# A change to a kernel

A Trainium2 kernel in Tile. Each change is traced through the code before it is run; then its result is given, and at the end why.

## The inputs

From the reference program:

~~~python
D_MODEL = 2048
BATCH = 1
SEQ = 512
DEPTH = 1
PLE_DIM = 256
SG_HEADS = 4
SG_HEAD_DIM = 128
SG_WIDTH = SG_HEADS * SG_HEAD_DIM
SG_CHUNK = 128
SC_GROUPS = 4
SC_GROUP_DIM = 128
SC_WIDTH = SC_GROUPS * SC_GROUP_DIM
SC_KERNEL = 3
GDN_HEADS = 8
GDN_HEAD_DIM = 128
GDN_WIDTH = GDN_HEADS * GDN_HEAD_DIM
GDN_CONV = 4
GDN_CHUNK = 64
MIX_WIDTH = SG_WIDTH + SC_WIDTH + GDN_WIDTH
D_FF = 4 * D_MODEL
EPS = 1e-6
IN_SIZES = (2 * SG_WIDTH, 3 * SC_WIDTH, 3 * GDN_WIDTH, GDN_WIDTH, GDN_HEADS, GDN_HEADS)
IN_COLS = int(sum(IN_SIZES))
IN_SPLITS = [int(s) for s in np.cumsum(IN_SIZES)[:-1]]
kernel_name = "hybrid_sgu_shortconv_gdn_block"
_first_inputs = setup_inputs
_narrow_inputs = setup_inputs
~~~

The reference program's inputs, by name, type and shape:

~~~text
x: float32 [1, 512, 2048]
p: float32 [1, 1, 512, 256]
norm_mix: float32 [1, 2048]
w_in: float32 [1, 2048, 6672]
sg_ln_g: float32 [1, 512]
sg_ln_b: float32 [1, 512]
sg_w: float32 [1, 4, 128, 128]
sg_b: float32 [1, 4, 128]
sc_conv: float32 [1, 3, 512]
gdn_conv: float32 [1, 4, 3072]
gdn_a_log: float32 [1, 8]
gdn_dt_bias: float32 [1, 8]
gdn_norm: float32 [1, 128]
out_norm_a: float32 [1, 512]
out_norm_b: float32 [1, 512]
w_o: float32 [1, 2048, 2048]
norm_ffn: float32 [1, 2048]
w_ff1: float32 [1, 2048, 8192]
w_ff2: float32 [1, 8192, 2048]
norm_ple: float32 [1, 2048]
w_ple_gate: float32 [1, 2048, 2048]
w_ple_proj: float32 [1, 256, 2048]
norm_final: float32 [2048]
~~~

## The kernel

This version passes the check below. Parts that the changes do not touch are left out, as marked.

~~~python
from contextlib import ExitStack
import numpy as np
import concourse.bass as bass
import concourse.tile as tile
from concourse import mybir
from concourse.masks import make_identity
from concourse._compat import with_exitstack
F32 = mybir.dt.float32
F32R = mybir.dt.float32r
BF16 = mybir.dt.bfloat16
U8 = mybir.dt.uint8
AF = mybir.ActivationFunctionType
ALU = mybir.AluOpType
AX = mybir.AxisListType
PSUM = bass.MemoryType.PSUM
P = 128
S = 512
NT = S // P
D = 2048
KD = D // P
DFF = 8192
H = 8
EPS = 1e-6
SG0, SC0, QKV0, Z0, AB0 = 0, 1024, 2560, 5632, 6656
NLEV = 7
WAIT = 16
# ... lines 27 to 35 stand in the diff
    j = np.arange(P)[None, :]
    low = np.zeros((P, P), np.float32)
    for l in range(NLEV):
        b = 1 << l
        low[((i // (2 * b)) == (j // (2 * b))) & ((i & b) != 0) & ((j & b) == 0)] = l + 1
    return low
@with_exitstack
def hybrid_block(ctx: ExitStack, tc: tile.TileContext, x, p, norm_mix, w_in, sg_ln_g, sg_ln_b, sg_w,
                 sg_b, sc_conv, gdn_conv, gdn_a_log, gdn_dt_bias, gdn_norm, out_norm_a, out_norm_b,
                 w_o, norm_ffn, w_ff1, w_ff2, norm_ple, w_ple_gate, w_ple_proj, norm_final,
                 lev_masks, out):
    nc = tc.nc
    x, p = x[0], p[0, 0]
    norm_mix, w_in, sg_ln_g, sg_ln_b, sg_w, sg_b = (a[0] for a in (norm_mix, w_in, sg_ln_g, sg_ln_b, sg_w, sg_b))
    sc_conv, gdn_conv = sc_conv[0], gdn_conv[0]
    w_o, w_ff1, w_ff2, w_ple_gate, w_ple_proj = (a[0] for a in (w_o, w_ff1, w_ff2, w_ple_gate, w_ple_proj))
    out = out[0]
    const = ctx.enter_context(tc.tile_pool(name="const", bufs=1))
# ... lines 54 to 60 stand in the diff
    sgctx = ExitStack()
    uvp = sgctx.enter_context(tc.tile_pool(name="uvp", bufs=1))
    uvg = uvp.tile([P, NT, 1024], F32, name="uvg")
    xctx = ExitStack()
    xp = xctx.enter_context(tc.tile_pool(name="xp", bufs=1))
    xt = [xp.tile([P, D], F32, name=f"x{tt}") for tt in range(NT)]
    gm = xp.tile([P, D], F32, name="gm")
    junk = xp.tile([P, D], BF16, name="junk")
    rh, rl = (r2.tile([P, KD, 256], F32R, name="r2") for _ in range(2))
    first = [(512, 240), (AB0, 16)]
    raw0 = uvg.rearrange("q a (b c) -> q (a b) c", c=256)
    nc.sync.dma_start(gm[:1], norm_mix.unsqueeze(0))
    for tt in range(NT):
        nc.sync.dma_start(xt[tt], x[tt * P:(tt + 1) * P])
        ks = slice(4 * tt, 4 * tt + 4)
        o = 0
        for c0, c in first:
            nc.sync.dma_start(raw0[:, ks, o:o + c],
                              w_in[4 * tt * P:(4 * tt + 4) * P, c0:c0 + c].rearrange("(a q) c -> q a c", q=P))
            o += c
    ident = const.tile([P, P], F32, name="ident")
    make_identity(nc, ident)
# ... lines 83 to 93 left out
    nc.scalar.activation(warm, eps, AF.Square)
# ... lines 95 to 104 left out
    for nm, src in (("gcw", gdn_conv.rearrange("j (g q) -> (j g) q", q=P)),
                    ("scw", sc_conv.rearrange("j (g q) -> (j g) q", q=P)),
                    ("ona", out_norm_a.rearrange("o (g q) -> (o g) q", q=P)),
                    ("onb", out_norm_b.rearrange("o (g q) -> (o g) q", q=P)),
                    ("gno", gdn_norm), ("sgb", sg_b)):
        n = src.shape[0]
        nc.scalar.dma_start(rows[r0:r0 + n], src)
        cols[nm] = (r0, n)
        r0 += n
    nrows = r0
    rows2 = gs.tile([2 * KD, P], F32, name="rows2")
    for i, src in enumerate((norm_ffn, norm_ple)):
        nc.scalar.dma_start(rows2[i * KD:(i + 1) * KD], src.rearrange("o (g q) -> (o g) q", q=P))
    alog = gs.tile([P, H], F32, name="alog")
    nc.scalar.dma_start(alog, gdn_a_log.broadcast_to([P, H]))
    dtb = gs.tile([P, H], F32, name="dtb")
    nc.scalar.dma_start(dtb, gdn_dt_bias.broadcast_to([P, H]))
    def rstd(dst, ssq, n, count):
        ms = small.tile([P, n], F32, name="rs_ms")
        nc.vector.tensor_scalar(ms, ssq, 1.0 / count, EPS, ALU.mult, ALU.add)
        nc.gpsimd.tensor_tensor(dst, ms, mhalf[:, :n], ALU.pow)
    def bc(ap, n):
# ... lines 127 to 152 stand in the diff
        o = 0
        for c0, c in segs:
            parts.append((lambda v, o=o, c=c: v[:, :, o:o + c],
                          wdram[k0 * P:(k0 + kc) * P, c0:c0 + c].rearrange("(a q) c -> q a c", q=P)))
            o += c
        return parts
    ahead = [0]
    bg = []
    def later(gen, wait=PUMP):
        bg.append([gen, wait])
    def step(entry):
        try:
            entry[1] = next(entry[0]) or PUMP
        except StopIteration:
            bg.remove(entry)
    def pump():
        for entry in list(bg):
            step(entry)
    def drain():
        while bg:
            pump()
    def tick():
        for entry in list(bg):
# ... lines 176 to 179 left out
        nc.tensor.matmul(ps, ah, bh, start=start, stop=False)
        nc.tensor.matmul(ps, ah, bl, start=False, stop=False)
        nc.tensor.matmul(ps, al, bh, start=False, stop=stop)
    def split(dh, dl, src, scale=None):
        if scale is None:
            nc.scalar.copy(dh, src)
            nc.vector.tensor_tensor(dl, src, dh.bitcast(F32), ALU.subtract)
        else:
            nc.scalar.activation(dh, src, AF.Copy, scale=scale)
            nc.vector.scalar_tensor_tensor(dl, src, scale, dh.bitcast(F32), ALU.mult, ALU.subtract)
    def transpose_split(pool, tag, src, th, tl, kt, tt):
        ps = pool.tile([P, 4, P], F32, name=tag)
        for q in range(4):
            nc.tensor.transpose(ps[:, q], src[:, q * P:(q + 1) * P], ident)
        split(th[:, kt:kt + 4, tt * P:(tt + 1) * P], tl[:, kt:kt + 4, tt * P:(tt + 1) * P], ps)
    pp = ctx
    pd = pp.enter_context(tc.tile_pool(name="pd", bufs=4, space=PSUM))
    pg = pp.enter_context(tc.tile_pool(name="pg", bufs=4, space=PSUM))
    XH = r1.tile([P, KD, S], F32R, name="XH")
    XL = r1.tile([P, KD, S], F32R, name="XL")
    def mix(k):
        return mixH[k // 8][:, k % 8], mixL[k // 8][:, k % 8]
    def token_major(wdram, segs, xh, xl, nk, psums, kc, order=None):
        n = sum(c for _, c in segs)
        order = order or range(0, nk, kc)
        for i, k0 in enumerate(order):
            wh, wl = wload((kc, n), seg_parts(wdram, segs, k0, kc))
            for a in range(kc):
                k = k0 + a
                for tt in range(NT):
                    ts = slice(tt * P, (tt + 1) * P)
                    mm3(psums[tt][:, :n], xh(k)[:, ts], xl(k)[:, ts], wh[:, a], wl[:, a],
                        i == 0 and a == 0, i == len(order) - 1 and a == kc - 1)
                    tick()
    def feature_major(src, nb, nk, kc, psums):
        for k0 in range(0, nk, kc):
            wh, wl = wload((kc, nb, P), src(k0, kc))
            for a in range(kc):
                k = k0 + a
                for b in range(nb):
                    ps = psums[b]
                    nc.tensor.matmul(ps, wh[:, a, b], XH[:, k], start=k == 0, stop=False)
                    nc.tensor.matmul(ps, wl[:, a, b], XH[:, k], start=False, stop=False)
                    nc.tensor.matmul(ps, wh[:, a, b], XL[:, k], start=False, stop=k == nk - 1)
                    tick()
    def col_blocks(w, cols):
        def src(k0, kc):
            return [(lambda v, b=b: v[:, :, b], w[k0 * P:(k0 + kc) * P, c:c + P].rearrange("(a q) c -> q a c", q=P))
                    for b, c in enumerate(cols)]
        return src
    ab = gs.tile([P, NT, 16], F32, name="ab")
    def gelu(tt, ps, segs):
        o = 0
        for c0, c in segs:
            nc.scalar.activation(uvg[:, tt, c0:c0 + c], ps[:, o:o + c], AF.Gelu_apprx_tanh)
            o += c
    for c in range(4):
        ps = pd.tile([P, 512], F32, name="d")
        nc.tensor.matmul(ps, ones[:1], gm[:1, c * 512:(c + 1) * 512], start=True, stop=True)
        nc.vector.tensor_copy(gm[:, c * 512:(c + 1) * 512], ps)
    for tt in range(NT):
        xv = xt[tt]
        ssq = small.tile([P, 1], F32, name="xssq")
        nc.scalar.activation(junk, xv, AF.Square, accum_out=ssq)
        rs = small.tile([P, 1], F32, name="xrs")
        rstd(rs, ssq, 1, D)
        for k in range(0, KD, 4):
            xs = xv[:, k * P:(k + 4) * P]
            nc.vector.scalar_tensor_tensor(xs, xs, rs, gm[:, k * P:(k + 4) * P], ALU.mult, ALU.mult)
        ks = slice(4 * tt, 4 * tt + 4)
        nc.scalar.copy(rh[:, ks], raw0[:, ks])
        nc.vector.tensor_tensor(rl[:, ks], raw0[:, ks], rh[:, ks].bitcast(F32), ALU.subtract)
        for k in range(0, KD, 4):
            transpose_split(pg, "g", xv[:, k * P:(k + 4) * P], XH, XL, k, tt)
    for tt in range(NT):
        ps = pd.tile([P, 512], F32, name="d")
        ts = slice(tt * P, (tt + 1) * P)
        for k in range(KD):
            mm3(ps[:, :256], XH[:, k, ts], XL[:, k, ts], rh[:, k], rl[:, k], k == 0, k == KD - 1)
# ... lines 259 to 261 left out
    ps = pg.tile([P, P], F32, name="g")
    nc.tensor.transpose(ps[:, :nrows], rows[:nrows], ident[:nrows, :nrows])
    ccol = gs.tile([P, P], F32, name="ccol")
    nc.vector.tensor_copy(ccol[:, :nrows], ps[:, :nrows])
    ps = pg.tile([P, P], F32, name="g")
    nc.tensor.transpose(ps[:, :2 * KD], rows2, ident[:2 * KD, :2 * KD])
    gcol = const.tile([P, 2 * KD], F32, name="gcol")
    nc.vector.tensor_copy(gcol, ps[:, :2 * KD])
    def cslice(nm):
        r0, n = cols[nm]
        return ccol[:, r0:r0 + n]
    ona, onb, gno, sgb = (cslice(nm) for nm in ("ona", "onb", "gno", "sgb"))
# ... lines 274 to 296 left out
    atd = [dram.tile([NT * (P + 1), P], F32, name=f"at{h}") for h in range(H)]
    td = [dram.tile([NT * (P + 1), P], F32, name=f"td{h}") for h in range(H)]
    nb = NT * P // BASE
    betad = dram.tile([S, H], F32, name="betad")
# ... lines 301 to 305 left out
    def prep():
        nc.vector.tensor_tensor(sp, av, mid(dtb, NT), ALU.add)
        nc.scalar.activation(t1, sp, AF.Abs)
        nc.scalar.activation(t1, t1, AF.Exp, scale=-1.0)
        nc.scalar.activation(t2, bv, AF.Exp, scale=-1.0)
        nc.scalar.activation(nea, alog, AF.Exp)
        nc.vector.tensor_scalar(t2, t2, 1.0, None, ALU.add)
# ... lines 313 to 315 left out
        nc.vector.tensor_scalar(t2, t1, 1.0, None, ALU.add)
        nc.scalar.activation(g, t2, AF.Ln)
        nc.vector.tensor_scalar(t2, t2, -1.0, None, ALU.add)
# ... lines 319 to 324 left out
        nc.vector.scalar_tensor_tensor(g, sp, 0.0, g, ALU.max, ALU.add)
        nc.vector.scalar_tensor_tensor(g, g, -1.0, mid(nea, NT), ALU.mult, ALU.mult)
        for _ in range(8):
            yield
        ps = pg.tile([P, 3, NT * H], F32, name="g")
# ... lines 330 to 335 left out
        nc.vector.tensor_tensor(gl, g, gh.bitcast(F32), ALU.subtract)
# ... lines 337 to 341 left out
        for h in range(H + 1):
            if h < H:
                gms[h] = [sg.tile([P, NT, P], F32R, name="gm" + nm, bufs=2) for nm in "hl"]
                for eng, t, v in zip((nc.gpsimd, nc.vector), gms[h], (gh, gl)):
                    eng.tensor_tensor(t, mid(triu, NT), bc(v[:, :, h].bitcast(F32), P), ALU.mult)
            if h:
                ps = pg.tile([P, NT, P], F32, name="g")
                for i, t in enumerate(gms[h - 1]):
# ... lines 350 to 354 left out
            yield
            if h % 2:
                yield
    sg = sgctx.enter_context(tc.tile_pool(name="sg", bufs=1))
    lng = sg.tile([P, 512], F32, name="lng")
    nc.scalar.dma_start(lng, sg_ln_g.unsqueeze(0).broadcast_to([P, 512]))
    lnb = sg.tile([P, 512], F32, name="lnb")
    nc.scalar.dma_start(lnb, sg_ln_b.unsqueeze(0).broadcast_to([P, 512]))
# ... lines 363 to 365 left out
    for h in range(4):
        nc.tensor.transpose(swps[:, h], sw[:, h], ident)
    swT = sg.tile([P, 4, P], F32, name="swT")
    nc.vector.tensor_tensor(swT, swps, mid(triu, 4), ALU.mult)
    mixH = [r2.tile([P, 8, S], F32R, name="r2")]
    mixL = [r2.tile([P, 8, S], F32R, name="r2")]
    vn = sg.tile([P, NT, 512], F32, name="vn")
    def ln():
        for tt in range(NT):
            v = uvg[:, tt, 512:].rearrange("q (h d) -> q h d", h=4)
            mu = sg.tile([P, 4], F32, name="mu", bufs=2)
            nc.vector.tensor_reduce(mu, v, AX.X, ALU.add)
            nc.vector.tensor_scalar(mu, mu, 1.0 / P, None, ALU.mult)
            vc = vn[:, tt].rearrange("q (h d) -> q h d", h=4)
            nc.vector.tensor_tensor(vc, v, bc(mu, P), ALU.subtract)
            sq = sg.tile([P, 4, P], F32, name="sgsq", bufs=2)
            nc.scalar.activation(sq, vc, AF.Square)
            var = sg.tile([P, 4], F32, name="var", bufs=2)
            nc.vector.tensor_reduce(var, sq, AX.X, ALU.add)
            rs = sg.tile([P, 4], F32, name="sgrs", bufs=2)
            rstd(rs, var, 4, P)
            nc.vector.tensor_tensor(vc, vc, bc(rs, P), ALU.mult)
            nc.vector.tensor_tensor(vn[:, tt], vn[:, tt], lng, ALU.mult)
            nc.vector.tensor_tensor(vn[:, tt], vn[:, tt], lnb, ALU.add)
            yield
            yield
            yield
# ... lines 393 to 399 stand in the diff
    drain()
# ... lines 401 to 407 stand in the diff
        yas = {}
        for i in range(4 + 3):
            if i < 4:
                hs = slice(i * P, (i + 1) * P)
                ps = pg.tile([P, NT, P], F32, name="g")
                nc.tensor.matmul(ps, swT[:, i], vn[:, :, hs], start=True, stop=True)
                ya = yas[i] = sg.tile([P, NT, P], F32, name="ya", bufs=4)
                nc.vector.scalar_tensor_tensor(ya, ps, sgb[:, i:i + 1], uvg[:, :, hs], ALU.add, ALU.mult)
                sq = sg.tile([P, 4, P], F32, name="sgsq", bufs=2)
                nc.scalar.activation(sq, ya, AF.Square)
                var = sg.tile([P, 4], F32, name="var", bufs=2)
                nc.vector.tensor_reduce(var, sq, AX.X, ALU.add)
                rs = sg.tile([P, 4], F32, name="sgrs", bufs=2)
                rstd(rs, var, 4, P)
                nc.vector.tensor_tensor(ya, ya, bc(rs, P), ALU.mult)
            if i >= 3:
                ps = pg.tile([P, NT, P], F32, name="g")
                for tt in range(NT):
                    nc.tensor.transpose(ps[:, tt], yas[i - 3][:, tt], ident)
                mh, ml = mix(i - 3)
                split(mh, ml, ps.rearrange("q a b -> q (a b)"), ona[:, i - 3:i - 2])
            yield
    mixd = [dram.tile([P, S], F32, name=f"mix{h}") for h in range(H)]
    gctx = ExitStack()
    if True:
        def conv(dst, src, taps, n, c):
            nc.scalar.activation(dst, src, AF.Copy, scale=taps[:, n - 1, c:c + 1])
            for j in range(1, n):
                nc.vector.scalar_tensor_tensor(dst[:, j:], src[:, :S - j], taps[:, n - 1 - j, c:c + 1], dst[:, j:],
                                               ALU.mult, ALU.add)
        def to_token(src):
            ps = pg.tile([P, NT, P], F32, name="g")
            for n in range(NT):
                nc.tensor.transpose(ps[:, n], src[:, n * P:(n + 1) * P], ident)
# ... lines 442 to 444 left out
        def ssq_of(src, nm, junk=None):
            r = gd.tile([P, NT], F32, name=nm, bufs=2)
            for n in range(NT):
                nc.scalar.activation(src[:, n] if junk is None else junk[:, n], src[:, n], AF.Square,
                                     accum_out=r[:, n:n + 1])
            return r
        def front(c, nm, ps):
            a = gd.tile([P, S], F32, name="f" + nm, bufs=1 if nm == "v" else 2)
            conv(a, ps, gcw, 4, c["h"] + {"q": 0, "k": 8, "v": 16}[nm])
            nc.scalar.activation(a, a, AF.Silu)
            c[nm] = a
        def gate_z(c, ps):
            c["z"] = gd.tile([P, S], F32, name="zs", bufs=2)
            nc.scalar.activation(c["z"], ps, AF.Silu)
        def gdn(c):
# ... lines 460 to 463 left out
            yield Y[0]
# ... lines 465 to 473 left out
            yield Y[1]
# ... lines 475 to 487 left out
            yield Y[2]
# ... lines 489 to 493 left out
            yield Y[3]
# ... lines 495 to 501 left out
            bd = blk[:]
            bd = bass.AP(tensor=bd.tensor, offset=bd.offset, ap=[list(bd.ap[0]), [BASE + 1, BASE]])
            nc.vector.tensor_scalar(rb, bd, EPS, None, ALU.add)
# ... lines 505 to 509 left out
            for j in range(BASE - 1):
                m = BASE - 1 - j
                pr = gd.tile([nb, BASE, BASE], F32, name="tbp", bufs=2)
                nc.gpsimd.tensor_tensor(pr[:, :m, :j + 1], blk[:, j, j + 1:].unsqueeze(2).broadcast_to([nb, m, j + 1]),
                                        tb[:, j, :j + 1].unsqueeze(1).broadcast_to([nb, m, j + 1]), ALU.mult)
                nc.gpsimd.tensor_tensor(tb[:, j + 1:, :j + 1], tb[:, j + 1:, :j + 1], pr[:, :m, :j + 1], ALU.add)
            nc.sync.dma_start(diag(td[h]), tb)
            while "v" not in f:
                yield 1
            yield Y[4]
# ... lines 520 to 522 left out
            yield WAIT
            while h and not done[h - 1]:
                yield 1
# ... lines 526 to 528 left out
            yield Y[5]
            nc.scalar.copy(U, back(T))
            for l in range(BASE.bit_length() - 1, NLEV):
                yield Y[6]
# ... lines 533 to 537 left out
                yield Y[7]
                ps = pg.tile([P, NT, P], F32, name="g")
                if l < NLEV - 1:
# ... lines 541 to 543 left out
                    yield Y[8]
                    nc.scalar.copy(U, back(T))
                else:
                    for n in range(NT):
                        nc.tensor.matmul(ps[:, n], pr[:, n], U[:, n], start=True, stop=True)
                    nc.scalar.copy(U[:P // 2, :, P // 2:], ps[:P // 2, :, P // 2:])
            o = gd.tile([P, NT, P], F32, name="o")
            st = None
            for n in range(NT):
                ks, qs = f["k"][:, n * P:(n + 1) * P], f["q"][:, n * P:(n + 1) * P]
                yield Y[9]
                if n:
                    ps = pg.tile([P, P], F32, name="g")
                    nc.tensor.matmul(ps, ks, st, start=True, stop=True)
                    w = gd.tile([P, P], F32, name="w")
                    nc.vector.scalar_tensor_tensor(w, ps, nber[:, n:n + 1], vb[:, n], ALU.mult, ALU.add)
                else:
                    w = vb[:, 0]
                if n:
                    yield Y[10]
# ... lines 564 to 566 left out
                nc.scalar.copy(vw, ps)
                if n < NT - 1:
                    vt = gd.tile([P, P], F32, name="vt")
                    nc.vector.tensor_scalar(vt, ps, etr[:, n:n + 1], None, ALU.mult)
                    yield Y[11]
# ... lines 572 to 574 left out
                    if n:
                        nc.vector.scalar_tensor_tensor(st2, st, el[:, n:n + 1], ps, ALU.mult, ALU.add)
                    else:
                        nc.vector.tensor_copy(st2, ps)
                if n:
                    ps = pg.tile([P, P], F32, name="g")
                    nc.tensor.matmul(ps, qs, st, start=True, stop=True)
                    nc.scalar.activation(o[:, n], ps, AF.Copy, scale=eg[:, n:n + 1])
                ps = pg.tile([P, P], F32, name="g")
                nc.tensor.matmul(ps, inT[:, n], vw, start=True, stop=True)
                if n:
                    nc.vector.tensor_tensor(o[:, n], o[:, n], ps, ALU.add)
# ... lines 587 to 590 left out
            oss = ssq_of(o, "oss", junk=gd.tile([P, NT, P], F32, name="pr"))
            cc = gd.tile([P, NT], F32, name="cc", bufs=2)
            nc.vector.tensor_tensor(cc, qrs, qrs, ALU.mult)
            nc.vector.tensor_tensor(cc, cc, oss, ALU.mult)
            ors = gd.tile([P, NT], F32, name="ors", bufs=2)
            rstd(ors, cc, NT, P)
            nc.vector.tensor_tensor(ors, ors, qrs, ALU.mult)
            nc.vector.tensor_tensor(o, o, bc(ors, P), ALU.mult)
            yield Y[12]
            ps = back(o)
            zs = f["z"]
            nc.vector.scalar_tensor_tensor(zs, ps.rearrange("q a b -> q (a b)"), gno, zs, ALU.mult, ALU.mult)
            nc.sync.dma_start(mixd[h], zs)
            done[h] = True
        done = [False] * H
        gd = None
        for h in range(H):
            c = {"h": h}
            ps = [pd.tile([P, S], F32, name="d") for _ in range(2)]
# ... lines 610 to 616 stand in the diff
                sct = tc.tile_pool(name="sct", bufs=1, side="right")
                sc = sct.__enter__()
                gd = gctx.enter_context(tc.tile_pool(name="gd", bufs=1))
            while h > 1 and not done[h - 2]:
                pump()
            front(c, "k", ps[0])
# ... lines 623 to 629 stand in the diff
            t = sc.tile([P, S], F32, name="st", bufs=2)
            nc.scalar.copy(t, ps[1])
            nc.vector.tensor_tensor(t, t, ps[2], ALU.mult)
            y = sc.tile([P, S], F32, name="sy")
            conv(y, t, scw, 3, gi)
            nc.vector.tensor_tensor(y, y, ps[0], ALU.mult)
            sq = sc.tile([P, S], F32, name="st", bufs=2)
            nc.scalar.activation(sq, y, AF.Square)
            for _ in range(4):
                yield
            sps = pg.tile([P, S], F32, name="g")
            nc.tensor.matmul(sps, ones, sq, start=True, stop=True)
            rs = sc.tile([P, S], F32, name="st", bufs=2)
            nc.scalar.activation(rs, sps, AF.Sqrt, bias=eps, scale=1.0 / P)
            nc.vector.reciprocal(rs, rs)
            nc.vector.tensor_tensor(y, y, rs, ALU.mult)
            mh, ml = mix(4 + gi)
            split(mh, ml, y, onb[:, gi:gi + 1])
        for gi in range(4):
            ps = [pd.tile([P, S], F32, name="d") for _ in range(3)]
            feature_major(col_blocks(w_in, [SC0 + 512 * i + gi * P for i in range(3)]), 3, KD, 2, ps)
            if gi == 1:
                drain()
                gctx.close()
                r2b = ctx.enter_context(tc.tile_pool(name="r2b", bufs=2))
                res = ctx.enter_context(tc.tile_pool(name="res", bufs=1))
# ... lines 656 to 662 stand in the diff
            next(gen)
            later(gen)
    hs = []
    def load_residual():
        yield from ()
        sct.__exit__(None, None, None)
        gsp.__exit__(None, None, None)
        hp = ctx.enter_context(tc.tile_pool(name="hp", bufs=1))
        for tt in range(NT):
            t = hp.tile([P, D], F32, name=f"h{tt}")
            nc.scalar.dma_start(t, x[tt * P:(tt + 1) * P])
            hs.append(t)
    def chain(*gens):
        for gen in gens:
            yield from gen
    last = bg.pop()
    later(chain(last[0], load_residual()), last[1])
    XH = r1.tile([P, KD, S], F32R, name="XH")
    XL = r1.tile([P, KD, S], F32R, name="XL")
    sets = [0]
    def banks(n=NT):
        pool, nm = ((pd, "d"), (pg, "g"))[sets[0] % 2]
        sets[0] += 1
        return [pool.tile([P, 512], F32, name=nm) for _ in range(n)], pool, nm
    def accumulate(tt, c, ps, scale=None):
        hc = hs[tt][:, c * 512:(c + 1) * 512]
        if scale is None:
            nc.vector.tensor_tensor(hc, hc, ps, ALU.add)
        else:
# ... lines 692 to 698 stand in the diff
        ps = pool.tile([P, S], F32, name=nm)
        for tt in range(NT):
# ... lines 701 to 721 stand in the diff
            nc.scalar.activation(ps[tt], hc, AF.Square, accum_out=ss[:, tt, c:c + 1])
        def rest():
            for j in (2 * c, 2 * c + 1):
                if g0 == 0 and j in FAST:
                    fast_tiles(j, pool, nm)
                    yield
                    yield
                else:
                    for k in (2 * j, 2 * j + 1):
                        plain_tile(k, pool, nm, g0)
                        yield
        later(rest())
    def rcols(ss, nm):
        s1 = res.tile([P, NT], F32, name=nm + "s")
        nc.vector.tensor_reduce(s1, ss, AX.X, ALU.add)
        r = res.tile([P, NT], F32, name=nm)
        rstd(r, s1, NT, D)
        return r
    ss = res.tile([P, NT, 4], F32, name="ss1")
    extra = {}
    for part in (1, 0):
# ... lines 743 to 749 stand in the diff
                for tt in range(NT):
# ... lines 751 to 770 stand in the diff
            for tt in range(NT):
                nc.tensor.transpose(ps[:, tt], ptok[:, tt], ident)
            split(pH[:, k], pL[:, k], ps.rearrange("q a b -> q (a b)"))
            yield
    ss2 = res.tile([P, NT, 4], F32, name="ss2")
    def pair_combos(v):
        b = v.rearrange("q (a b) -> q a b", b=P)
# ... lines 778 to 813 stand in the diff
                k = 2 * j + a
                for b, dst in ((0, ba), (1, bd)):
                    for h0, h1 in ((0, HS), (HS, S)) if i == 0 and a == 0 and b else ((0, S),):
                        nc.tensor.matmul(dst.rearrange("q a b -> q (a b)")[:, h0:h1], wh[:, a, b], XH[:, k, h0:h1],
                                         start=False, stop=False)
                    nc.tensor.matmul(dst, wl[:, a, b], XH[:, k], start=False, stop=False)
# ... lines 820 to 834 stand in the diff
              for t, o in ((hb[0], 0), (hb[0], 8), (hb[1], 0))]
    def up():
        for g in range(2 * NCH):
            yield from up_group(g, *((pg, "g") if g == 1 else (pd, "d")))
    def down(ch, c):
        ps, pool, nm = banks() if ch == NCH - 1 else ([pg.tile([P, 512], F32, name="g") for _ in range(NT)], pg, "g")
        for half in range(2):
            hh, hl = hidden[(2 * ch + half) % 3]
            k0 = 4 * ch + 2 * half
            wh, wl = wload((2, 512), seg_parts(w_ff2, [(c * 512, 512)], k0, 2))
            for a in range(2):
                for tt in range(NT):
                    ts = slice(tt * P, (tt + 1) * P)
                    mm3(ps[tt], hh[:, a, ts], hl[:, a, ts], wh[:, a], wl[:, a], not half and a == 0, half == 1 and a == 1)
                    tick()
            if half and ch < NCH - 1:
                for tt in range(NT):
                    accumulate(tt, c, ps[tt], rf)
# ... lines 853 to 869 stand in the diff
        for _ in down(NCH - 1, c):
            pass
        if c == 1:
            pk = r2b.tile([P, 8, S], F32R, name="r2")
            pH, pL = pk[:, 0:2], pk[:, 2:4]
            entry = bg.pop()
            later(chain(entry[0], load_p(pd, "d")), entry[1])
    rp = res.tile([P, NT], F32, name="rp")
    def scale_cols():
        s1 = res.tile([P, NT], F32, name="rps")
        nc.vector.tensor_reduce(s1, ss2, AX.X, ALU.add)
        rstd(rp, s1, NT, D)
        yield
    later(scale_cols())
    ss = res.tile([P, NT, 5], F32, name="ss3")
# ... lines 885 to 891 stand in the diff
        pj = pjs[:, (c0 // 512) % 2, tt, c0 % 512:c0 % 512 + n]
        hc = hs[tt][:, c0:c0 + n]
        nc.scalar.activation(ps[:, :n], ps[:, :n], AF.Sigmoid, scale=rp[:, tt:tt + 1])
        nc.vector.tensor_tensor(pj, pj, ps[:, :n], ALU.mult)
        nc.vector.tensor_tensor(hc, hc, pj, ALU.add)
        nc.scalar.activation(ps[:, :n], hc, AF.Square, accum_out=ss[:, tt, i:i + 1])
        nc.vector.tensor_tensor(hc, hc, gr[:, c0 % 512:c0 % 512 + n], ALU.mult)
    xh, xl = lambda k: XH[:, k], lambda k: XL[:, k]
    ple(0)
    ple(1)
    for c0, n, i in ((0, 512, 0), (512, 512, 1), (1024, 512, 2), (1536, 256, 3)):
        if i in (1, 2):
# ... lines 904 to 917 stand in the diff
        for k in range(KD):
            mm3(ps[tt][:, :256], xh(k)[:, ts], xl(k)[:, ts], rh[:, k], rl[:, k], k == 0, k == KD - 1)
        finish(tt, 1792, 256, 4, ps[tt], gr)
        s1 = small.tile([P, 1], F32, name="fs")
        nc.vector.tensor_reduce(s1, ss[:, tt], AX.X, ALU.add)
        rr = small.tile([P, 1], F32, name="fr")
        rstd(rr, s1, 1, D)
        ht = hs[tt]
        nc.scalar.activation(ht[:, :768], ht[:, :768], AF.Copy, scale=rr)
        nc.sync.dma_start(out[tt * P:(tt + 1) * P, :768], ht[:, :768])
        nc.vector.tensor_scalar(ht[:, 768:], ht[:, 768:], rr, None, ALU.mult)
        nc.scalar.dma_start(out[tt * P:(tt + 1) * P, 768:], ht[:, 768:])
_INS = ['x', 'p', 'norm_mix', 'w_in', 'sg_ln_g', 'sg_ln_b', 'sg_w', 'sg_b', 'sc_conv', 'gdn_conv',
        'gdn_a_log', 'gdn_dt_bias', 'gdn_norm', 'out_norm_a', 'out_norm_b', 'w_o', 'norm_ffn', 'w_ff1',
        'w_ff2', 'norm_ple', 'w_ple_gate', 'w_ple_proj', 'norm_final']
_OUTS = [((1, 512, 2048), 'float32')]
def kernel(**inputs):
    import concourse.bacc as bacc
    from concourse.bass_utils import run_bass_kernel_spmd
# ... lines 937 to 939 left out
    for name, a in named:
        arrays[f"in_{name}_dram"] = a
        args.append(nc.dram_tensor(f"in_{name}_dram", a.shape, mybir.dt.from_np(a.dtype), kind="ExternalInput").ap())
    for i, (shape, dtype) in enumerate(_OUTS):
        args.append(nc.dram_tensor(f"out_{i}_dram", shape, mybir.dt.from_np(np.dtype(dtype)), kind="ExternalOutput").ap())
# ... lines 945 to 948 left out
~~~

## The check

Each version is built for the chip and then run in the instruction-level simulator with its race detector on. The run must end, and the outputs must be finite and agree with the reference within bounds. A version can fail by a data race, a semaphore race, a deadlock, NaN or inf, wrong values, a read of memory that it has not written, or a refusal by the build. The simulator fills memory that was never written with NaN and refuses most reads of bytes that still belong to an earlier tile. Tile gives a tile its slot at its first write; tiles of one tag take their slots in the order in which the code first writes them, while other ready work may be reordered; a deadlock over slots is found when the kernel is built.

## Change 1, to the kernel above

~~~diff
--- before.py
+++ after.py
@@ -27,9 +27,16 @@
 Y = (13, 1, 3, 3, 9, 6, 4, 3, 3, 1, 3, 4, 12)
 BASE = 16
 PUMP = 3
+GLOW = ()
+ILOW = (1, 3, 5, 7)
+RING = 2816
+KC1 = 1
+KC2 = 2
+KC3 = 1
 HS = S // 2
-FAST = (0, 1, 2, 3, 4, 6)
-PLAIN = (5, 7)
+FAST = (0, 1, 2, 3, 4, 5, 6, 7)
+PLAIN = ()
+NXR = 8
 AHEAD1 = 200
 def block_levels():
     i = np.arange(P)[:, None]
@@ -54,7 +61,9 @@
     dram = ctx.enter_context(tc.tile_pool(name="dram", bufs=1, space=bass.MemoryType.DRAM))
     r1 = ctx.enter_context(tc.tile_pool(name="r1", bufs=1))
     r2 = ctx.enter_context(tc.tile_pool(name="r2", bufs=2))
-    wst = ctx.enter_context(tc.tile_pool(name="wst", bufs=3))
+    wst = ctx.enter_context(tc.tile_pool(name="wst", bufs=1))
+    ring = [wst.tile([P, RING], dt, name=nm) for nm, dt in (("wraw", F32), ("wh", F32R), ("wl", F32R))]
+    spot = [0]
     small = ctx.enter_context(tc.tile_pool(name="small", bufs=2))
     gsp = tc.tile_pool(name="gs", bufs=1, side="right")
     gs = gsp.__enter__()
@@ -127,26 +136,30 @@
         return ap.unsqueeze(2).broadcast_to([ap.shape[0], ap.shape[1], n])
     def mid(ap, n):
         return ap.unsqueeze(1).broadcast_to([ap.shape[0], n, ap.shape[1]])
-    def wload(shape, parts, dst=None, combine=None):
+    def place(n):
+        at = spot[0] if spot[0] + n <= RING else 0
+        spot[0] = at + n
+        return at
+    def wload(shape, parts, dst=None, combine=None, low=nc.vector):
         n = int(np.prod(shape))
+        at = place(n)
         def view(t):
-            t = t[:, :n]
+            t = t[:, at:at + n]
             if len(shape) == 1:
                 return t
             if len(shape) == 2:
                 return t.rearrange("q (a b) -> q a b", a=shape[0])
             return t.rearrange("q (a b c) -> q a b c", a=shape[0], b=shape[1])
-        raw = wst.tile([P, 1024], F32, name="wraw")
+        rv = view(ring[0])
         if dst is None:
-            dst = view(wst.tile([P, 1024], F32R, name="wh")), view(wst.tile([P, 1024], F32R, name="wl"))
-        rv = view(raw)
+            dst = view(ring[1]), view(ring[2])
         with tc.high_priority(offset=ahead[0]):
             for sel, src in parts:
                 nc.sync.dma_start(sel(rv), src)
             if combine:
                 combine(rv)
             nc.scalar.copy(dst[0], rv)
-            nc.vector.tensor_tensor(dst[1], rv, dst[0].bitcast(F32), ALU.subtract)
+            low.tensor_tensor(dst[1], rv, dst[0].bitcast(F32), ALU.subtract)
         return dst
     def seg_parts(wdram, segs, k0, kc):
         parts = []
@@ -393,7 +406,7 @@
     later(prep())
     ps = [pd.tile([P, 512], F32, name="d") for _ in range(NT)]
     segs = [(752, 272), (0, 120)]
-    token_major(w_in, segs, lambda k: XH[:, k], lambda k: XL[:, k], KD, ps, 2)
+    token_major(w_in, segs, lambda k: XH[:, k], lambda k: XL[:, k], KD, ps, KC1)
     for tt in range(NT):
         gelu(tt, ps[tt], segs)
     ahead[0] = 2000
@@ -401,7 +414,7 @@
     later(ln())
     ps = [pg.tile([P, 512], F32, name="g") for _ in range(NT)]
     segs = [(120, 392)]
-    token_major(w_in, segs, lambda k: XH[:, k], lambda k: XL[:, k], KD, ps, 2)
+    token_major(w_in, segs, lambda k: XH[:, k], lambda k: XL[:, k], KD, ps, KC1)
     for tt in range(NT):
         gelu(tt, ps[tt], segs)
     def sgu():
@@ -610,7 +623,7 @@
             if h == 0:
                 drain()
                 later(sgu())
-            feature_major(col_blocks(w_in, [QKV0 + 1024 + h * P, QKV0 + h * P]), 2, KD, 4, ps)
+            feature_major(col_blocks(w_in, [QKV0 + 1024 + h * P, QKV0 + h * P]), 2, KD, KC2, ps)
             if h == 0:
                 drain()
                 sgctx.close()
@@ -623,7 +636,7 @@
             front(c, "q", ps[1])
             later(gdn(c))
             ps = [pd.tile([P, S], F32, name="d") for _ in range(2)]
-            feature_major(col_blocks(w_in, [QKV0 + 2048 + h * P, Z0 + h * P]), 2, KD, 4, ps)
+            feature_major(col_blocks(w_in, [QKV0 + 2048 + h * P, Z0 + h * P]), 2, KD, KC2, ps)
             front(c, "v", ps[0])
             gate_z(c, ps[1])
         def short_conv(gi, ps):
@@ -656,7 +669,9 @@
                 mixH.append(r2b.tile([P, 8, S], F32R, name="r2"))
                 mixL.append(r2b.tile([P, 8, S], F32R, name="r2"))
                 for h in range(H):
-                    mt = res.tile([P, S], F32, name="xa" if h % 2 else "xs")
+                    if h % 2 == 0:
+                        mt2 = res.tile([P, 4, HS], F32, name="xs").rearrange("q (t a) b -> q t (a b)", t=2)
+                    mt = mt2[:, h % 2]
                     nc.sync.dma_start(mt, mixd[h])
                     split(*mix(8 + h), mt)
             gen = short_conv(gi, ps)
@@ -692,7 +707,7 @@
             nc.vector.scalar_tensor_tensor(hc, ps, scale[:, tt:tt + 1], hc, ALU.mult, ALU.add)
         return hc
     def grow(src, c):
-        t = res.tile([P, 512], F32, name="xs")
+        t = res.tile([P, 4, HS], F32, name="xs")[:, :2].rearrange("q a b -> q (a b)")
         nc.scalar.dma_start(t, src[:, c * 512:(c + 1) * 512].broadcast_to([P, 512]))
         return t
     def plain_tile(k, pool, nm, g0):
@@ -701,21 +716,37 @@
             nc.tensor.transpose(ps[:, tt * P:(tt + 1) * P], hs[tt][:, k * P:(k + 1) * P], ident)
         split(XH[:, k], XL[:, k], ps, gcol[:, g0 + k:g0 + k + 1])
     def fast_tiles(j, pool, nm):
-        xa = res.tile([P, 2, 2, HS], F32, name="xa")
-        for i in range(2):
-            k = 2 * j + i
-            ps = pool.tile([P, S], F32, name=nm)
+        ps = []
+        for k in (2 * j, 2 * j + 1):
+            t = pool.tile([P, S], F32, name=nm)
             for tt in range(NT):
-                nc.tensor.transpose(ps[:, tt * P:(tt + 1) * P], hs[tt][:, k * P:(k + 1) * P], ident)
-            nc.scalar.activation(xa[:, i], ps.rearrange("q (a b) -> q a b", a=2), AF.Copy, scale=gcol[:, k:k + 1])
-        xs = res.tile([P, 3, HS], F32, name="xs")
-        nc.vector.tensor_tensor(xs[:, 0], xa[:, 0, 1], xa[:, 1, 1], ALU.add)
-        nc.vector.tensor_tensor(xs[:, 1], xs[:, 0], xa[:, 0, 0], ALU.subtract)
-        nc.vector.tensor_tensor(xs[:, 2], xa[:, 1, 0], xs[:, 1], ALU.subtract)
-        nc.vector.tensor_tensor(xa[:, 0, 1], xa[:, 0, 0], xa[:, 0, 1], ALU.subtract)
-        ks = slice(2 * j, 2 * j + 2)
-        split(XH[:, ks], XL[:, ks], xa.rearrange("q a b c -> q a (b c)"))
-        split(*extra[j], xs)
+                nc.tensor.transpose(t[:, tt * P:(tt + 1) * P], hs[tt][:, k * P:(k + 1) * P], ident)
+            ps.append(t)
+        g = [gcol[:, k:k + 1] for k in (2 * j, 2 * j + 1)]
+        xs = res.tile([P, 4, HS], F32, name="xs")
+        lo, hi = slice(0, HS), slice(HS, S)
+        def fma(dst, i, half, other, op):
+            nc.vector.scalar_tensor_tensor(dst, ps[i][:, half], g[i], other, ALU.mult, op)
+        nc.scalar.activation(xs[:, 3], ps[0][:, hi], AF.Copy, scale=g[0])
+        fma(xs[:, 0], 1, hi, xs[:, 3], ALU.add)
+        fma(xs[:, 1], 0, lo, xs[:, 0], ALU.subtract)
+        fma(xs[:, 2], 1, lo, xs[:, 1], ALU.add)
+        fma(xs[:, 3], 0, lo, xs[:, 3], ALU.subtract)
+        k = 2 * j
+        split(XH[:, k, lo], XL[:, k, lo], ps[0][:, lo], g[0])
+        split(XH[:, k + 1], XL[:, k + 1], ps[1], g[1])
+        split(XH[:, k, hi], XL[:, k, hi], xs[:, 3])
+        for parts, low in zip(extra[j], (False, True)):
+            o = 0
+            for i, t in enumerate(parts):
+                n = t.shape[1]
+                if low:
+                    hi_ = high[i] if len(high) == len(parts) else high[0][:, o:o + n]
+                    nc.vector.tensor_tensor(t, xs[:, o:o + n], hi_.bitcast(F32), ALU.subtract)
+                else:
+                    nc.scalar.copy(t, xs[:, o:o + n])
+                o += n
+            high = parts
     def residual(c, ps, pool, nm, ss, g0, scale=None):
         for tt in range(NT):
             hc = accumulate(tt, c, ps[tt], scale)
@@ -743,7 +774,7 @@
         for c in range(4):
             ps, pool, nm = banks()
             token_major(w_o[part * 1024:(part + 1) * 1024], [(c * 512, 512)], lambda k: mix(8 * part + k)[0],
-                        lambda k: mix(8 * part + k)[1], 8, ps, 2)
+                        lambda k: mix(8 * part + k)[1], 8, ps, KC3)
             if part and c == 0:
                 drain()
             if part:
@@ -751,20 +782,28 @@
                     accumulate(tt, c, ps[tt])
                 if c == 3:
                     xb = [r2b.tile([P, 16, HS], F32R, name="r2") for _ in range(2)]
-                    for i in range(4):
-                        o = 6 * (i % 2)
-                        extra[FAST[i]] = xb[i // 2][:, o:o + 3], xb[i // 2][:, o + 3:o + 6]
-                    extra[FAST[4]] = xb[0][:, 12:15], xb[1][:, 12:15]
+                    xr = res.tile([P, NXR, HS], F32R, name="xr")
+                    three = [t[:, i:i + 3] for t in xb for i in range(0, 15, 3)] + [xr[:, i:i + 3] for i in range(0, NXR - 2, 3)]
+                    one = [xb[0][:, 15:], xb[1][:, 15:]] + [xr[:, i:i + 1] for i in range(NXR // 3 * 3, NXR)]
+                    for j in FAST[:5]:
+                        extra[j] = [three.pop(0)], [three.pop(0)]
+                    if len(three) > 1:
+                        extra[FAST[5]] = [three.pop(0)], [three.pop(0)]
+                    else:
+                        extra[FAST[5]] = [three.pop(0)], [one.pop(0) for _ in range(3)]
             else:
                 if c == 3:
                     hb = [r2.tile([P, 16, HS], F32R, name="r2") for _ in range(2)]
-                    extra[FAST[5]] = hb[1][:, 8:11], hb[1][:, 11:14]
+                    extra[FAST[6]] = [hb[1][:, 8:11]], [hb[1][:, 11:14]]
+                    one += [hb[1][:, 14:15], hb[1][:, 15:]]
+                    for j in FAST[7:]:
+                        extra[j] = [one.pop(0) for _ in range(3)], [one.pop(0) for _ in range(3)]
                 residual(c, ps, pool, nm, ss, 0)
     rf = rcols(ss, "rf")
     nc.vector.tensor_tensor(rf, rf, rf, ALU.mult)
     def load_p(pool, nm):
         for k in range(2):
-            ptok = res.tile([P, NT, P], F32, name="xa")
+            ptok = res.tile([P, 4, HS], F32, name="xs")[:, :2].rearrange("q a (b c) -> q (a b) c", b=2)
             nc.scalar.dma_start(ptok, p.rearrange("(a q) c -> q a c", q=P)[:, :, k * P:(k + 1) * P])
             yield 5
             ps = pool.tile([P, NT, P], F32, name=nm)
@@ -778,36 +817,50 @@
         nc.vector.tensor_tensor(b[:, 4:6], b[:, 0:4:3], b[:, 1:2].broadcast_to([P, 2, P]), ALU.subtract)
         nc.vector.tensor_tensor(b[:, 1], b[:, 3], b[:, 4], ALU.add)
         nc.vector.tensor_tensor(b[:, 6], b[:, 2], b[:, 1], ALU.subtract)
+    def pairs(e):
+        return tuple(z[:, 0] for z in e)
     def up_group(g, pool, nm):
         ba, bb, bc_, bd = (pool.tile([P, 2, HS], F32, name=nm) for _ in range(4))
         def src(j):
             return w_ff1[2 * j * P:(2 * j + 2) * P, g * 256:(g + 1) * 256].rearrange("(a q) c -> q a c", q=P)
         for i, j in enumerate(FAST):
             wh, wl = wload((7 * P,), [(lambda v: v[:, :4 * P].rearrange("q (a c) -> q a c", a=2), src(j))],
-                           combine=pair_combos)
+                           combine=pair_combos, low=nc.gpsimd if g in GLOW and i in ILOW else nc.vector)
             k = 2 * j
-            eh, el_ = extra[j]
-            xs = [(XH[:, k, :HS], XL[:, k, :HS]), (XH[:, k + 1, :HS], XL[:, k + 1, :HS]), (eh[:, 2], el_[:, 2]),
-                  (XH[:, k + 1, HS:], XL[:, k + 1, HS:]), (eh[:, 0], el_[:, 0]), (eh[:, 1], el_[:, 1]),
-                  (XH[:, k, HS:], XL[:, k, HS:])]
+            e = list(zip(*(z if len(z) > 1 else [z[0][:, q:q + 1] for q in range(3)] for z in extra[j])))
+            xs = [(XH[:, k, :HS], XL[:, k, :HS]), (XH[:, k + 1, :HS], XL[:, k + 1, :HS]), pairs(e[2]),
+                  (XH[:, k + 1, HS:], XL[:, k + 1, HS:]), pairs(e[0]), pairs(e[1]), (XH[:, k, HS:], XL[:, k, HS:])]
             for m, (slot, dst, half) in enumerate(((0, bc_, 0), (2, ba, 0), (3, bd, 0), (6, ba, 1), (4, bc_, 1),
                                                    (1, bb, 0), (5, bb, 1))):
                 ws = slice(slot * P, (slot + 1) * P)
                 xh, xl = xs[m]
-                stop = i == len(FAST) - 1 and m in (4, 6)
+                stop = i == len(FAST) - 1 and m in ((4, 6) if PLAIN else (2, 3, 4, 6))
                 ps = dst[:, half]
                 nc.tensor.matmul(ps, wh[:, ws], xh, start=i == 0 and m in (0, 1, 2, 5), stop=False)
                 nc.tensor.matmul(ps, wl[:, ws], xh, start=False, stop=False)
                 nc.tensor.matmul(ps, wh[:, ws], xl, start=False, stop=stop)
                 if m % 2:
                     tick()
+            if PLAIN or i < len(FAST) - 1:
+                yield
+        s = res.tile([P, 4, HS], F32, name="xs")
+        nc.scalar.copy(s[:, 0], bc_[:, 0])
+        nc.vector.tensor_tensor(s[:, 1], s[:, 0], bb[:, 0], ALU.subtract)
+        nc.vector.tensor_tensor(s[:, 2], s[:, 1], bb[:, 1], ALU.add)
+        sa, v = s[:, 0:4:2], s[:, 1:4:2]
+        nc.vector.tensor_tensor(v, s[:, 1:3], bc_[:, 1:2].broadcast_to([P, 2, HS]), ALU.subtract)
+        def finish():
+            nc.vector.tensor_tensor(sa, sa, ba, ALU.add)
+            nc.vector.tensor_tensor(v, v, bd, ALU.add)
+            hh, hl = hidden[g % 3]
+            for o, t in ((0, sa), (1, v)):
+                nc.scalar.activation(t, t, AF.Relu)
+                nc.scalar.activation(t, t, AF.Square)
+                dh, dl = (z[:, o].rearrange("q (a b) -> q a b", a=2) for z in (hh, hl))
+                split(dh, dl, t)
+        if not PLAIN:
+            finish()
             yield
-        s = res.tile([P, 3, HS], F32, name="xs")
-        v = res.tile([P, 2, HS], F32, name="xa")
-        nc.scalar.copy(s[:, 0], bc_[:, 0])
-        nc.vector.tensor_tensor(s[:, 1], s[:, 0], bb[:, 0], ALU.add)
-        nc.vector.tensor_tensor(s[:, 2], s[:, 1], bb[:, 1], ALU.add)
-        nc.vector.tensor_tensor(v, s[:, 1:], bc_[:, 1:2].broadcast_to([P, 2, HS]), ALU.subtract)
         for i, j in enumerate(PLAIN):
             wh, wl = wload((2, 2, P), [(lambda v: v.rearrange("q a b c -> q a (b c)"), src(j))])
             for a in range(2):
@@ -820,15 +873,7 @@
                     nc.tensor.matmul(dst, wh[:, a, b], XL[:, k], start=False, stop=i == len(PLAIN) - 1 and a == 1)
                     tick()
             if i == len(PLAIN) - 1:
-                sa = s[:, 0:3:2]
-                nc.vector.tensor_tensor(sa, sa, ba, ALU.add)
-                nc.vector.tensor_tensor(v, v, bd, ALU.add)
-                hh, hl = hidden[g % 3]
-                for o, t in ((0, sa), (1, v)):
-                    nc.scalar.activation(t, t, AF.Relu)
-                    nc.scalar.activation(t, t, AF.Square)
-                    dh, dl = (z[:, o].rearrange("q (a b) -> q a b", a=2) for z in (hh, hl))
-                    split(dh, dl, t)
+                finish()
             yield
     NCH = DFF // 512
     hidden = [(t[:, o:o + 4].rearrange("q (a b) c -> q a (b c)", a=2), t[:, o + 4:o + 8].rearrange("q (a b) c -> q a (b c)", a=2))
@@ -853,17 +898,22 @@
             yield
         if ch == NCH - 1:
             residual(c, ps, pool, nm, ss2, KD, rf)
+    spot[0] = 0
     u = up()
     for _ in range(16):
         next(u)
     drain()
     for ch in range(NCH - 1):
         for c in range(4):
-            for _ in down(ch, c):
+            if ch == 0 and c == 0:
                 next(u)
+            for i, _ in enumerate(down(ch, c)):
                 next(u)
+                if ch or c < 3 or i == 0:
+                    next(u)
     for _ in u:
         pass
+    sets[0] += 1
     XH = r1.tile([P, KD, S], F32R, name="XH")
     XL = r1.tile([P, KD, S], F32R, name="XL")
     for c in range(4):
@@ -885,7 +935,7 @@
     pjs = r2b.tile([P, 2, NT, 512], F32, name="r2")
     def ple(c):
         ps, pool, nm = banks()
-        token_major(w_ple_proj, [(c * 512, 512)], lambda k: pH[:, k], lambda k: pL[:, k], 2, ps, 2)
+        token_major(w_ple_proj, [(c * 512, 512)], lambda k: pH[:, k], lambda k: pL[:, k], 2, ps, KC3)
         for tt in range(NT):
             nc.scalar.copy(pjs[:, c % 2, tt], ps[tt])
     def finish(tt, c0, n, i, ps, gr):
@@ -904,14 +954,15 @@
             ple(i + 1)
         gr = grow(norm_final.unsqueeze(0), c0 // 512)
         ps, pool, nm = banks()
-        token_major(w_ple_gate, [(c0, n)], xh, xl, KD, ps, 2 if n == 512 else 4)
+        token_major(w_ple_gate, [(c0, n)], xh, xl, KD, ps, KC3 if n == 512 else 2 * KC3)
         for tt in range(NT):
             finish(tt, c0, n, i, ps[tt], gr)
     drain()
     rh = r2.tile([P, KD, 256], F32R, name="r2")
     rl = r2b.tile([P, KD, 256], F32R, name="r2")
-    for k0 in range(0, KD, 4):
-        wload((4, 256), seg_parts(w_ple_gate, [(1792, 256)], k0, 4), dst=(rh[:, k0:k0 + 4], rl[:, k0:k0 + 4]))
+    for k0 in range(0, KD, 2 * KC3):
+        ks = slice(k0, k0 + 2 * KC3)
+        wload((2 * KC3, 256), seg_parts(w_ple_gate, [(1792, 256)], k0, 2 * KC3), dst=(rh[:, ks], rl[:, ks]))
     ps, pool, nm = banks()
     for tt in range(NT):
         ts = slice(tt * P, (tt + 1) * P)
~~~

### Trace

1. Hunks in order.
- Constants: `RING = 2816`, `KC1..KC3`, `FAST` is all 8 pairs, `PLAIN = ()`, `NXR = 8`, `GLOW = ()`.
- `wst`: three single ring tiles `wraw`, `wh`, `wl` with a Python cursor `spot`, in place of 3 × 1024 slots.
- `wload`: `place(n)`, views at `at:at + n`, `low` engine.
- `token_major` and `feature_major` callers: smaller `kc`.
- `mt`, `grow`, `ptok`: all on tag `xs`, [P,4,HS]; tag `xa` is gone.
- `fast_tiles`: two PSUM tiles live, `fma` from PSUM, `extra` as lists.
- `extra`: new F32R tile `xr` in `res`, lists `three` and `one`.
- `up_group`: `e`, `stop`, moved yields, sign change, `finish`.
- Driver: `spot[0] = 0`, new `next(u)` counts, `sets[0] += 1`.
- PLE loads: `KC3`.

2. Ring. The largest loads are 7·128 = 896 (up), 2·512 = 1024 (down) and 2·3·128 = 768, all under 2816. Are weights overwritten before their matmuls are traced? Every caller issues all matmuls of a load before the next `wload`. `up_group` yields after the `m` loop, and `down` yields after its `a` loop. The printed background generators call no `wload`. Each read therefore precedes the next overwrite in trace order, and Tile derives the write-after-read wait from the tile's access history. `dst[1]` reads `rv` and `dst[0]` at the same `at`. The final loads with `dst=` use only `ring[0]`, n = 2·256 = 512, with `ks` matching. `g in GLOW` is never true, so `low` stays `nc.vector`.

3. Space, per partition. `wst` goes from 9 × 4096 = 36864 to 3 × 11264 = 33792 bytes, −3072. `res` before: `xa` 4096 plus `xs` 3072 = 7168. After: `xs` 4096 plus `xr` 8·256·4 = 8192, which is 12288, +5120. The net growth is 2048 bytes. Lines that allocate are left out, so the total cannot be formed; this stays open.

4. `mt2`: [P,4,256] seen as `q t (a b)` is [P,2,512]. For h=0 it writes t=0, h=1 writes t=1, and h=2 takes a new tile once both splits have read. `grow` gives [:, :2] as 512 columns. `ptok` as `(a b) c` with b=2 is [P,4,128], the shape of the source.

5. Does one `xs` slot deadlock? In the PLE tail `gr` lives over `token_major` and `finish`. The last `rest()`, with g0=KD, uses `plain_tile` and takes no `xs`. `load_p` is chained at c=1 of the last chunk and needs the tag earlier: the entry popped there is `rest()` of c=1 (4 yields), then about 12 ticks. `down` gives 16 ticks per c, and c=2, 3 give 32. The body of `tick` is left out. `ple(0)` reads `pH` and comes before the first `grow`, so `ptok` is traced ahead of `gr`. In `up_group`, `s` is created and consumed by `finish()` before the yield.

6. `extra` allocation. `three` has 5+5 entries from `xb` plus `range(0, 6, 3)`, that is `xr[0:3]` and `xr[3:6]`: 12. `one` is `xb0[15]`, `xb1[15]`, `xr[6]`, `xr[7]`. FAST[:5] takes 10, two remain, so `len(three) > 1` gives j=5 both `xr` triples. j=6 takes `hb[1][8:11]` and `[11:14]`. `one` grows to 6 with `hb[1]` 14 and 15, and j=7 pops all six. `hidden` uses `hb[0]` 0:16 and `hb[1]` 0:8. All regions are disjoint.

7. The `extra` write loop. For single-part entries, high copies `xs[:, 0:3]`, and low takes `high[0]` since the lengths agree at 1. For j=7, n=1 and o=0,1,2 pair with `high[i]`. In `up_group`, `z[0][:, q:q+1]` or the singles are zipped, `e[q]` is (hi, lo), and `pairs` gives [P,256]. j=6,7 run in `rest()` of c=3, created after `extra` is filled.

8. Algebra. Let A_lo, A_hi, B_lo, B_hi be the scaled transposes.
- `xs3` = A_hi, `xs0` = B_hi + A_hi, as before.
- `xs1` = A_lo − xs0, the negative of the old value.
- `xs2` = B_lo + xs1 = B_lo − old xs1, unchanged.
- `xs3` = A_lo − A_hi goes to `XH[:, k, hi]`, as the old `xa[:, 0, 1]` did.
`e[1]` feeds only m=5, target `bb[:, 0]`, and `s[:, 1] = s[:, 0] − bb[:, 0]` restores the sign. Each `fma` and `split` has one PSUM tensor input, with `g[i]` a pointer scalar; the Trainium skill, "PSUM — Partial Sum Buffer", allows one such input on VectorE.

9. Aliasing in `s`. `v = s[:, 1:4:2]` is rows 1 and 3, and the input `s[:, 1:3]` is rows 1 and 2. Row 1 is updated in place, row 3 gets s2 − bc1, and row 2 is never written by that instruction. No written element is read later in the stream. `s2` was formed from the old `s1` first, and `sa` is rows 0 and 2. The old values are reproduced.

10. PSUM flags. Starts are at i=0 for m=0 (`bc_`), 1 (`ba`), 2 (`bd`), 5 (`bb`), one per bank. m=3, 4, 6 write the other half with cleared bits and overwrite. `bd[:, 1]` was written only by the PLAIN matmuls. With `PLAIN = ()` no matmul targets `(bd, 1)`: the tuple list holds `(3, bd, 0)` alone. The printed PLAIN loop also handled `h1 == S` separately for b=1 at i=0, a=0, which is the first write of that half.

11. Following step 10. `finish` runs `tensor_tensor(v, v, bd, ALU.add)` with `bd` as the whole [P,2,HS] tile. Algebra check with the products: old output rows are v0 = bc0+bb0−bc1+bd0 and v1 = bc0+bb0+bb1−bc1+bd1. From the FAST pairs, v1 needs four products and `bd1` held only the plain contribution, so the correct `bd1` is now zero. Nothing writes zero there: `start` clears bits, not data, and no memset is printed. In group g=0, `bd` is the fourth `pd` tile, and columns 256:512 of that bank still hold an earlier tile's bytes, a `w_o` accumulator or a `fast_tiles` transpose. The read at i=7 of g=0 takes bytes this tile never wrote, and the simulator refuses this read of bytes that belong to an earlier tile. `ba`, `bb` and `bc_` have both halves written, so only `bd` is affected.

12. Driver counts. Each group yields 8 times, 7 plus 1 after `finish`, so 32 groups give 256. The first 16 finish g=0,1. Chunk 0 adds 1+4+4+4+3 = 16, and chunks 1 to 14 add 16 each: 16 + 240 = 256, with no `StopIteration`. In ch=0, g=2 finishes at next 24, in c=1, into `hidden[2]`. g=3 finishes at next 32, after the last half of `down(0, 3)` has been traced, so `hidden[0]` is free. In ch=1, g=4 finishes at next 40, after c=1's second half, and writes `hidden[4 % 3 = 1]`, while `down(1, c)` reads `hidden[2]` and `hidden[0]`. g=5 writes `hidden[2]` at next 48, the end of c=3. The rotation holds.

13. Weighing. A build refusal over the extra 2048 bytes, or over a tile whose half is unwritten, is possible but not shown by printed lines. The read of `bd[:, 1]` in the first `finish()` is certain on every schedule and comes before any wrong value reaches an output. The forecast is a refused read of PSUM bytes that still belong to an earlier tile.

Verdict before the run: it reads memory that it has not written, or goes out of bounds (chance of passing: 4 in 100).

### Result

The version read memory that it had not written, or went out of bounds.

~~~text
RuntimeError: Attempt to read data for psum tensor d_7850 (id: 404) accessed memory that's potentially conflicting with
  - d_7726 (line 721, id: 400)
~~~

## Trying a fix

Step 11 found this fault: `d_7850` (id 404) is the `bd` tile of g=0, and `d_7726` (line 721, id 400) is likely its slot's earlier transpose tile. The repair must add only `bd`'s written half when `PLAIN` is empty.

~~~diff
--- before.py
+++ after.py
@@ -852,5 +852,6 @@
         def finish():
             nc.vector.tensor_tensor(sa, sa, ba, ALU.add)
-            nc.vector.tensor_tensor(v, v, bd, ALU.add)
+            nd = 2 if PLAIN else 1
+            nc.vector.tensor_tensor(v[:, :nd], v[:, :nd], bd[:, :nd], ALU.add)
             hh, hl = hidden[g % 3]
             for o, t in ((0, sa), (1, v)):
~~~

With `PLAIN = ()` the add covers `v[:, :1]` and `bd[:, :1]` alone. `v[:, 1]` already holds bc0+bb0+bb1−bc1 in the old signs, so its absent term is zero. No tile, slot or yield count changes. The remaining risk is a fault further on that the refusal hid, in the `xs` chain, the ring or the `hidden` rotation, or rounding past the bounds with eight fast pairs. The rotation and algebra check out, so a pass is likelier. Chance of passing: 86 in 100.

The patched version passed the check.

The run confirms that narrowing the add clears the refusal and that this input's outputs stay within bounds; the patched version was not run on a chip. It cures the fault and gives up no overlap and no part of the change. No other printed line reads this `bd` tile. `GLOW = ()` leaves the `nc.gpsimd` choice in `up_group` unused, so this run says nothing of it.

## Why change 1 failed

The rule that decides the case is the check's own: most reads of bytes that still belong to an earlier tile are refused, this add's read of `bd` among them. The same add stood in the passing kernel, where the `PLAIN` matmuls wrote columns 256:512 of `bd` first.

A chip would be harmed too (not run): the Trainium skill, "PSUM — Partial Sum Buffer", states that a group's first matmul clears written-bits, not data, so stale values would be added into `v[:, 1]`.

The trace in hindsight. Steps 10 and 11 decided it.

Step 8 says "Each `fma` and `split` has one PSUM tensor input". The third `split` in `fast_tiles` reads `xs[:, 3]` from SBUF and has none. Step 10 quotes "`h1 == S`"; the printed code is `((0, HS), (HS, S)) if i == 0 and a == 0 and b`. Step 2 says that every caller issues all matmuls of a load before the next `wload`; the final `w_ple_gate` loads with `dst=` are all issued before their matmuls, which is harmless because those matmuls read `rh` and `rl`, not the ring. None of these affects the finding.

Step 5's "about 12 ticks" rested on the left-out body of `tick`, and step 3 left the space total open. The patched version passed with the same pools and tags, which settles the space and slot doubts for the check. By the diff's line count, the line in the message is `t = pool.tile([P, S], F32, name=nm)` in `fast_tiles`, so of the two owners that step 11 left open it is the transpose tile. That the reading tile is `bd` of g=0 is inferred from the code; the passing run bears out `bd`.

To carry over. When a constant empties a loop of matmuls, list for each PSUM tile the columns that the remaining instructions write and compare them with every later read of that tile. A `start` matmul does not zero the columns it leaves unwritten.
